# A change to a kernel

A Trainium2 kernel in Tile. Each change is traced through the code before it is run; then its result is given, and at the end why.

## The inputs

From the reference program:

~~~python
D_MODEL = 1024
BATCH = 1
SEQ = 512
DEPTH = 1
HEAD_DIM = 64
MEM_LEN = 256
NORM_EPS = 1e-6
NEG = -1e30
SCALE = HEAD_DIM ** -0.5
A_HEADS = 4
A_CONFIGS = ((128, 1), (512, 4), (2048, 16))
B_HEADS = 4
SB_BLOCK = 128
C_HEADS = 4
C_KV_HEADS = 2
C_WINDOW = 128
D_HEADS = 4
MOBA_BLOCK = 256
MOBA_TOPK = 3
MOBA_QCHUNK = 16
BAND_BLOCK = 128
REL_BUCKETS = 32
REL_MAX_DIST = 2048
A_BIAS_LO = 0
C_BIAS_LO = A_HEADS
D_BIAS_LO = A_HEADS + C_HEADS
REL_HEADS = A_HEADS + C_HEADS + D_HEADS
X_HEADS = 4
X_HEAD_DIM = 64
X_W = X_HEADS * X_HEAD_DIM
X_SCALE = X_HEAD_DIM ** -0.5
D_FF = 4 * D_MODEL
A_W = A_HEADS * HEAD_DIM
B_W = B_HEADS * HEAD_DIM
C_QW = C_HEADS * HEAD_DIM
C_KVW = C_KV_HEADS * HEAD_DIM
D_W = D_HEADS * HEAD_DIM
IN_WIDTH = 3 * A_W + 3 * B_W + C_QW + 2 * C_KVW + 3 * D_W
MIX_WIDTH = A_W + B_W + C_QW + D_W
DEPTH_2 = 2
CTX_LEN = 256
GRID_W = 64
A_WIDTH = 512
A_GROUPS = 4
CHUNK = 128
B_HEADS_2 = 8
B_QK_DIM = 64
B_V_DIM = 2 * B_QK_DIM
Q_BLOCK = 128
CONV_W = 3
def setup_inputs(seed=0):
    out = dict(first_inputs(seed))
    for name, value in second_inputs(seed + 1).items():
        if name != "x":
            out[name + "_2"] = value
    return out
def setup_inputs(seed=0):
    import zlib
    import numpy as np
    out = dict(_drawn_inputs(seed))
    spreads = {}
    factors = {'g_group': 3.155,
     'sinks': 8.0,
     'g_cross': 8.0,
     'g_mem': 8.0,
     'g_mlp': 3.232,
     'norm1_g_2': 4.537,
     'norm2_g_2': 19.636,
     'sgu_ln_g_2': 52.279,
     'sgu_b_2': 52.221,
     'q_norm_g_2': 31.46,
     'k_norm_g_2': 33.232,
     'lam_q1_2': 3.578,
     'lam_k1_2': 200.0,
     'lam_q2_2': 6.678,
     'lam_k2_2': 200.0,
     'subln_g_2': 200.0,
     'ffn_conv_b_2': 19.925}
    for name, (base, spread) in spreads.items():
        noise = np.random.default_rng([zlib.crc32(name.encode()), seed]).standard_normal(out[name].shape)
        drawn = base * np.exp(spread * noise) if base else spread * noise
        out[name] = __import__('jax').numpy.asarray(drawn.astype(out[name].dtype))
    for name, factor in factors.items():
        out[name] = (out[name] * factor).astype(out[name].dtype)
    return out
~~~

## The kernel

This version passes the check below. Parts that the changes do not touch are left out, as marked.

~~~python
import copy
import heapq
import math
from contextlib import ExitStack
import numpy as np
import concourse.bass as bass
import concourse.tile as tile
from concourse import mybir
F32 = mybir.dt.float32
F32R = mybir.dt.float32r
AF = mybir.ActivationFunctionType
ALU = mybir.AluOpType
AX = mybir.AxisListType
PSUM = bass.MemoryType.PSUM
DRAM = bass.MemoryType.DRAM
P = 128
D = 1024
KT = 8
S = 512
CT = 256
# ... lines 21 to 35 left out
        self.k, self.T, self.nt, self.which, self.wh = kern, T, T // P, which, None
class Kern:
    def __init__(self, tc, I, out, ctx):
        self.tc, self.nc, self.I, self.out, self.ctx = tc, tc.nc, I, out, ctx
# ... lines 40 to 42 left out
        self.chain, self.last_pe, self.spent = False, None, 0.0
        self.pe_log = []
    def nm(self, s):
        self.uid += 1
        return f"{s}_{self.uid}"
# ... lines 48 to 59 left out
    def load(self, dst, src, ahead=None):
# ... lines 61 to 69 left out
    def mm(self, out, lhsT, rhs, **k):
        self.spent += math.prod(out.shape[1:]) * self.c_mm * (1 if rhs.dtype == F32R else 4)
        return self.pe(self.nc.tensor.matmul(out, lhsT, rhs, **k))
    def tr(self, out, *a, **k):
        self.spent += math.prod(out.shape[1:]) * self.c_mm * 2
        return self.pe(self.nc.tensor.transpose(out, *a, **k))
    def after(self, delay, fn, res=(), need=()):
        flag = []
        self.seq += 1
        heapq.heappush(self.pend, (self.clock + delay, self.seq, fn, res, need, flag))
        return flag
# ... lines 81 to 97 left out
    def run(self, streams, share=None, chain=False, tune=None):
        self.clock, self.pend, self.chain, self.last_pe = 0.0, [], chain, None
# ... lines 100 to 104 left out
        done, wait, spent = [False] * n, [None] * n, [0.0] * n
# ... lines 106 to 124 left out
    def wchunk(self, st, src):
        nc = self.nc
        if len(src.shape) == 3:
            src = src.rearrange("p a b -> p (a b)")
        elif len(src.shape) == 4:
            src = src.rearrange("p a b c -> p (a b c)")
        total, F = src.shape[1], st.wF
        pieces = []
# ... lines 133 to 144 left out
    def proj_t(self, ps, W, X, off=0):
        mm = self.mm
# ... lines 147 to 152 left out
    def proj_ts(self, ps, W, X, off=0):
        mm = self.mm
# ... lines 155 to 162 left out
    def proj_x(self, ps, W, X, i, N):
        mm = self.mm
        sl = slice(i * P, (i + 1) * P)
# ... lines 166 to 175 left out
    def rstd_b(self, st, xs, width, mid=None):
        nc = self.nc
        T, nt, lt = st.T, st.nt, self.lat_us
# ... lines 179 to 208 left out
    def norm_hl(self, st, xs, width, gain, shift=None, mid=None):
        nc = self.nc
        lt = self.lat_us
        rb = yield from self.rstd_b(st, xs, width, mid)
        H = []
        for j, x in enumerate(xs):
# ... lines 215 to 221 left out
            else:
                nc.scalar.activation(hl[:, 0, :], t, AF.Identity, bias=shift(j), scale=1.0)
                nc.vector.scalar_tensor_tensor(hl[:, 1, :], t, shift(j), hl[:, 0, :].bitcast(F32),
                                               ALU.add, ALU.subtract)
            H.append(hl)
        yield self.pause(lt["nh"] * len(xs) * T_S(st))
        return H
    def square(self, st, sums, k, x, sl, j, scale=1.0):
# ... lines 230 to 232 left out
        for o in range(sl.start, sl.stop, w):
            q = acc[:, o:o + w] if j == 0 else st.th()
            nc.scalar.activation(q, x[:, o:o + w], AF.Square, scale=scale)
# ... lines 236 to 239 left out
    def norm_half(self, st, hf, sums, xs, H, gain, shift, r1=None):
        nc, lt = self.nc, self.lat_us
        w, nt = st.T // 2, st.nt // 2
        sl = slice(hf * w, hf * w + w)
        yield self.pause(lt["sq"] - 1.5)
        yield self.when(st.r_tp)
        ps = st.ps_tp()
        for k, (acc, *last) in enumerate(sums):
            for i in range(nt):
                c, o = 2 * (k * nt + i), i * P
                self.mm(ps[:, c:c + 2], acc[:, sl.start + o:sl.start + o + P], self.ones[:, :2], start=True, stop=False)
                self.mm(ps[:, c:c + 2], last[hf][:, o:o + P], self.ones[:, :2], start=False, stop=True)
        self.hold(st.r_tp, lt["tp"])
        two = len(sums) == 2
# ... lines 254 to 262 left out
        yield self.pause(lt["pow"])
        yield self.when(st.r_tp)
        pb = st.ps_tp()
        for i in range(nr):
            o = (i + nt) % nr if two else i
            self.mm(pb[:, i * P:(i + 1) * P], rs[:, o:o + 1].to_broadcast([P, P]), self.ident, start=True, stop=True)
        self.hold(st.r_tp, lt["nb"])
        for j, x in enumerate(xs):
            t = st.th()
            nc.vector.scalar_tensor_tensor(t, x[:, sl], gain(j), pb[:, :w], ALU.mult, ALU.mult)
            nc.scalar.activation(H[j][:, 0, sl], t, AF.Identity, bias=shift(j), scale=1.0)
            if j % 2:
                nc.scalar.activation(t, t, AF.Identity, bias=shift(j), scale=1.0)
                nc.gpsimd.tensor_tensor(H[j][:, 1, sl], t, H[j][:, 0, sl].bitcast(F32), op=ALU.subtract)
            else:
                nc.vector.scalar_tensor_tensor(H[j][:, 1, sl], t, shift(j), H[j][:, 0, sl].bitcast(F32),
                                               ALU.add, ALU.subtract)
            if two and j == 3:
                t = st.th()
                nc.scalar.activation(t, pb[:, w:2 * w], AF.Copy)
                nc.scalar.dma_start(r1[:, sl], t)
        yield
    def tail(self, st, X, weights, A, update, norm):
        T, w = st.T, st.T // 2
        for n in range(KT - st.keep):
            ps = st.ps_mm()
            self.proj_t(ps, weights(n), A)
            update(n, ps, slice(0, T))
            self.square(st, norm["sums"], 0, X[n], slice(0, T), n)
            yield
        Ws = [weights(n) for n in range(KT - st.keep, KT)]
        for hf in range(2):
            sl = slice(hf * w, hf * w + w)
            for n, W in zip(range(KT - st.keep, KT), Ws):
                ps = st.ps_mm()[:, :w]
                self.proj_t(ps, W, [a[:, :, sl] for a in A])
                update(n, ps, sl)
                self.square(st, norm["sums"], 0, X[n], sl, n)
                yield
            yield from self.norm_half(st, hf, xs=X, **norm)
    def consts(self):
        nc, I = self.nc, self.I
        cp = self.cpool = self.pool(self.ctx, "const")
        def load(name, shape, key=None, src=None):
            t = cp.tile(shape, F32, tag=name, name=name)
            self.load(t, I[key or name] if src is None else src)
# ... lines 309 to 316 stand in the diff
        nc.vector.memset(self.mhalf, -0.5)
        with self.tc.high_priority():
            self.gv1 = load("gv1", [P, 6, KT])
    def make_bias(self, st, ap):
        nc, I = self.nc, self.I
        rel = self.cload("rel", [32, 12])
        w = 640
        self.vec_d = self.dpool.tile([12, w], F32, tag="vec_d", name="vec_d")
        for a, b in ((0, 512), (512, w)):
# ... lines 326 to 329 left out
            ps = st.ps_mm()
# ... lines 331 to 339 left out
    def bias_turn(self, st, ap, r, width):
        t = ap.tile([P, 512], F32, tag="bias", bufs=2, name=self.nm("bias"))
        ps = st.ps_mm()
        self.mm(ps[:, :width], self.anti, r[:, :width], start=True, stop=True)
        self.nc.scalar.activation(t[:, :width], ps[:, :width], AF.Copy, scale=8.0)
        return t
    def block1_proj(self, st, es):
        nc, I = self.nc, self.I
        bp = self.b4pool
        lt = self.lat_us
# ... lines 350 to 353 left out
        with ExitStack() as e2:
# ... lines 355 to 358 left out
            for j in range(KT):
                x = xp.tile([P, S], F32, tag="x", bufs=8, name=self.nm("x"))
                hl = st.hl()
                with self.tc.high_priority():
                    self.load(x, I["xT"][:, j, :])
                    g = self.gv1[:, 0, j:j + 1]
                    nc.scalar.activation(hl[:, 0, :], x, AF.Copy, scale=g)
                    nc.vector.scalar_tensor_tensor(hl[:, 1, :], x, g, hl[:, 0, :].bitcast(F32), ALU.mult, ALU.subtract)
# ... lines 367 to 377 left out
        def stat():
            for i in range(4):
                for k, a in enumerate((acc, q)):
# ... lines 381 to 384 left out
            self.after(lt["pow"], spread, [(st.r_tp, lt["tp"] + 1.0)])
        def spread():
            pb = st.ps_tp()
            for i in range(4):
                self.mm(pb[:, i * P:(i + 1) * P], rs[:, i:i + 1].to_broadcast([P, P]), self.ident, start=True, stop=True)
            nc.scalar.activation(rb, pb, AF.Copy)
            spread_done.append(1)
        spread_done = []
        self.after(4.0, stat)
        yield
        def proj_pair(ci, scale=1.0):
            t = bp.tile([P, 2, 512], F32, tag="b4", bufs=6, name=self.nm("qk"))
            out = []
            for a in range(2):
                W = early.pop(ci + a, None) or self.wchunk(st, I["w1t"][ci + a])
                ps = st.ps_mm()
# ... lines 401 to 418 left out
        R = self.R = {}
# ... lines 420 to 427 left out
        tp = st.ps_tp()
# ... lines 429 to 441 left out
    def block1_attn(self, st, ap):
        nc, I = self.nc, self.I
        R, lt = self.R, self.lat_us
# ... lines 445 to 448 left out
        pair = {}
        def when(r):
            return lambda: r[0] <= self.clock
        def hold(r, us):
            r[0] = self.clock + us
            r.sort()
# ... lines 455 to 505 left out
        def softmax_head(m, t, q, k, v, off, T, width, sink=None):
# ... lines 507 to 509 left out
            pr = pair.setdefault((m, t), {})
            for i in range(4):
                lo = 0 if sink is None else max(i - 1, 0) * P
# ... lines 513 to 548 left out
        def stick_head(t, q, k, v, off):
# ... lines 550 to 552 left out
            pr = pair.setdefault((1, t), {})
# ... lines 554 to 638 left out
        qh = [(cq[:, h % 2, :], 64 * (h // 2)) for h in range(4)]
# ... lines 640 to 642 left out
    def block1_cross(self, st, ap):
        nc, I, lt = self.nc, self.I, self.lat_us
# ... lines 645 to 653 left out
        X = []
# ... lines 655 to 690 left out
        for hp in range(2):
            yt = st.ps_av()
            for h in (2 * hp, 2 * hp + 1):
                o = 64 * (h % 2)
                for i in range(4):
# ... lines 696 to 704 left out
                    nc.scalar.activation(s[:, :CT], ps[:, :CT], AF.Exp, bias=nm[:, 0:1], scale=1.0,
                                         accum_out=nm[:, 1:2])
# ... lines 707 to 721 left out
        self.X = X
    def block1_mlp(self, st):
        nc, I = self.nc, self.I
        L = self.lay[0]
        gg = self.small()
        g = lambda m: (lambda j: self.gv1[:, m, j:j + 1])
        X = self.X
        H = yield from self.norm_hl(st, X, D, g(4))
        yield
        lo = 0
# ... lines 732 to 758 left out
        st.X = X
        st.H = [st.hl() for _ in range(KT)]
# ... lines 761 to 764 left out
        nc, I = self.nc, self.I
# ... lines 766 to 792 left out
        nc.scalar.activation(th, cflat, AF.Tanh, scale=0.5)
# ... lines 794 to 798 left out
    def ada_tiles(self, l):
        cp, I, L = self.cpool, self.I, self.lay[l]
# ... lines 801 to 805 left out
    def ada(self, st, l, ap, n0=0, n1=24):
        nc, I = self.nc, self.I
        cp = self.cpool
# ... lines 809 to 811 left out
        L = self.lay[l]
        mod, adab, gn = L["mod"], L["adab"], L["gn"]
        for n in range(n0, n1):
# ... lines 815 to 823 left out
            row = ap.tile([P, 256], F32, tag="row", bufs=1, name=self.nm("row"))
            nc.scalar.activation(row, ps, AF.Copy)
            self.hold(st.r_mm, 1.0)
            yield
            yield self.pause(1.0)
            yield self.when(st.r_tp)
# ... lines 830 to 832 left out
            self.hold(st.r_tp, 0.8)
            nc.vector.tensor_tensor(mod[:, 2 * n:2 * n + 2, :], pm[:, :4].rearrange("p (b c) -> p b c", c=2),
                                    adab[:, 2 * n:2 * n + 2].unsqueeze(2).to_broadcast([P, 2, 2]), ALU.add)
            if n in (7, 19):
                key, gi, m = ("G1", 0, 1) if n == 7 else ("G2", 1, 4)
                nc.vector.scalar_tensor_tensor(L[key], mod[:, 8 * m:8 * m + 8, :], 1.0,
                                               gn[:, gi, :].unsqueeze(2).to_broadcast([P, KT, 2]), ALU.add, ALU.mult)
# ... lines 840 to 844 left out
    def layer_params(self, l):
        nc, I = self.nc, self.I
        cp = self.cpool
        L = self.lay[l]
        def bc(key, width, tag):
            t = cp.tile([P, width], F32, tag=tag, bufs=1, name=self.nm(tag))
            self.load(t, I[key][l:l + 1, :].to_broadcast([P, width]))
# ... lines 852 to 854 left out
        pr = self.mpool.tile([P, 2, 64], F32, tag="lampr", name=self.nm("lampr"))
        nc.vector.tensor_tensor(pr, lv[:, 0:2, :], lv[:, 2:4, :], ALU.mult)
        nc.vector.tensor_reduce(dd[:, 0:2], pr, AX.X, ALU.add)
        nc.scalar.activation(dd[:, 2:4], dd[:, 0:2], AF.Exp)
        nl = L["nlam"] = cp.tile([P, 1], F32, tag=f"nlam{l}", name=f"nlam{l}")
        nc.vector.tensor_tensor(nl, dd[:, 2:3], dd[:, 3:4], ALU.subtract)
# ... lines 861 to 868 left out
        lk = L["lnk"] = cp.tile([P, 1], F32, tag=f"lnk{l}", name=f"lnk{l}")
# ... lines 870 to 873 left out
        for nme, sc in (("q", 0.125), ("k", 1.0)):
            gt = bc(nme + "g", 64, f"{nme}g{l}")
            if sc != 1.0:
                nc.vector.tensor_scalar(gt, gt, sc, None, op0=ALU.mult)
# ... lines 878 to 881 left out
        L["cw"] = self.cload(f"cw{l}", [P, 4, 3], src=I["convw"][l])
        L["fcw"] = self.cload(f"fcw{l}", [P, 44, 3], src=I["ffncw"][l])
        L["fcb"] = self.cload(f"fcb{l}", [P, 44], src=I["ffncb"][l])
    def rope_params(self, l, ap):
        nc, I = self.nc, self.I
        L = self.lay[l]
        C = ap.tile([P, 4, 4, 64], F32, tag="rc", name=self.nm("rc"))
        Sn = ap.tile([P, 4, 4, 64], F32, tag="rs", name=self.nm("rs"))
        raw = [ap.tile([P, 4, 64], F32, tag="tk", bufs=4, name=self.nm("rr")) for _ in range(2)]
# ... lines 891 to 893 left out
        for g in range(4):
            gt = L["kg" if g < 2 else "qg"]
            nc.vector.tensor_tensor(C[:, :, g, :], raw[0], gt[:, None, :].to_broadcast([P, 4, 64]), ALU.mult)
            gw = gt.rearrange("p (a h f) -> p a h f", a=2, h=2)
            for hf in range(2):
                nc.vector.tensor_tensor(half(Sn[:, :, g, :])[:, :, :, hf, :], half(raw[1])[:, :, :, hf, :],
                                        gw[:, None, :, 1 - hf, :].to_broadcast([P, 4, 2, 16]), ALU.mult)
        L["rc"], L["rs"] = C, Sn
    def qk_tok(self, st, l, src, i, ap, gains=None):
        nc = self.nc
        L = self.lay[l]
        v4 = lambda t: t.rearrange("p (j d) -> p j d", j=4)
        tk = lambda nme: ap.tile([P, 256], F32, tag="tk", bufs=st.tkb, name=self.nm(nme))
        sq = tk("sq")
        nc.scalar.activation(sq, src, AF.Square)
        ss = self.small()
# ... lines 910 to 916 stand in the diff
            t2 = tk("t2")
            nc.vector.tensor_tensor(t1, src, L["rc"][:, i, :, :].rearrange("p g d -> p (g d)"), ALU.mult)
            a5 = lambda t: t.rearrange("p (j h f) -> p j h f", h=2, f=16)
            sn = L["rs"][:, i, :, :].rearrange("p g d -> p (g d)")
            for hf in range(2):
                nc.vector.tensor_tensor(a5(t2)[:, :, hf, :], a5(src)[:, :, 1 - hf, :], a5(sn)[:, :, hf, :], ALU.mult)
            nc.vector.tensor_tensor(t1, t1, t2, ALU.add)
        nc.vector.tensor_tensor(v4(t1), v4(t1), ss[:, 8:12].unsqueeze(2).to_broadcast([P, 4, 64]), ALU.mult)
        return t1
    def pause(self, us):
        t = self.clock + self.spent + us
        return lambda: self.clock >= t
    def when(self, r):
        return lambda: r[0] <= self.clock
    def hold(self, r, us):
        r[0] = self.clock + self.spent + us
        r.sort()
    def proj_tok(self, st, W, H, i, sinks):
        yield self.when(st.r_mm)
        ps = st.ps_mm()[:, :256]
        self.proj_x(ps, W, H, i, 256)
        w = 256 // len(sinks)
        for k, t in enumerate(sinks):
# ... lines 940 to 958 stand in the diff
                    yield lambda f=flags[-1 if i == 0 else max(-2, -len(flags))]: bool(f)
# ... lines 960 to 973 stand in the diff
            for i in range(nt):
                yield from self.proj_tok(st, W, H, i, [V[:, i, :]])
            for hh in range(2):
                nc.scalar.dma_start(self.vd[l][2 * c + hh], V[:, :, hh * P:(hh + 1) * P])
        yield lambda: bool(flags[-1])
    def attention(self, st, l, H, ap):
        nc, I = self.nc, self.I
        L, lt = self.lay[l], self.lat_us
        T, nt = st.T, st.nt
        lat = st.which == 0
# ... lines 984 to 1000 stand in the diff
            V = {}
            for h in range(8):
# ... lines 1003 to 1038 stand in the diff
                    if h > 0:
                        yield lambda h=h: bool(G[h - 2]["done"])
                    for k in range(2):
                        V = G[h + k]["V"] = ap.tile([P, nkt, P], F32, tag="V", bufs=3, name=self.nm("V"))
                        if lat:
                            self.load(V[:, nt:, :], vd[h + k])
                    W = self.wchunk(st, I["winv"][l, 10 + h // 2])
# ... lines 1046 to 1052 left out
        def attend():
            for h in range(8):
                g = G[h]
                yield lambda g=g: len(g["f"]) == nt and all(g["f"]) and "ready" in g
                t0 = self.clock + lt["tp"]
                yield lambda t0=t0: self.clock >= t0
# ... lines 1059 to 1088 stand in the diff
            at, turned, vf, pv = [], [], [], vflags[-1]
            def turn(b, w):
                if b == 0:
                    at.append(ap.tile([P, nkt, P], F32, tag="at", bufs=st.atb, name=self.nm("at")))
                tp = st.ps_tp()
                for j in range(w):
                    self.tr(tp[:, j * P:(j + 1) * P], p0[:, (b + j) * P:(b + j + 1) * P], self.ident)
                nc.scalar.activation(at[0][:, b:b + w, :], tp[:, :w * P].rearrange("p (j t) -> p j t", t=P), AF.Copy)
                if b + w < nkt:
                    self.after(0, lambda: turn(b + w, min(4, nkt - b - w)), [(st.r_tp, lt["tp"])])
                else:
                    turned.append(1)
                    self.after(lt["at"], lambda: (values(), vf.append(1)), [(st.r_av, lt["av"] if i == nt - 1 else 0)],
                               [pv, ysl] if i == nt - 1 else [pv])
            def values():
                if i == 0:
                    g["o"] = st.ps_av()
                for j in range(nkt):
                    self.mm(g["o"][:, sl], at[0][:, j, :], g["V"][:, j, :], start=j == 0, stop=j == nkt - 1)
                st.r_at[-1] = self.clock
# ... lines 1109 to 1112 left out
            def sub_norm():
                o, sm = g["o"], self.small()
                y = ap.tile([P, T], F32, tag="sl", bufs=1, name=self.nm("ysl"))
                for m in range(nt):
                    ms = slice(m * P, (m + 1) * P)
                    nc.scalar.activation(y[:, ms], o[:, ms], AF.Square, accum_out=sm[:, m:m + 1])
                nc.vector.tensor_tensor(dh[:, 4:4 + nt], dh[:, :nt], dh[:, :nt], ALU.mult)
                nc.vector.tensor_scalar(dh[:, 4:4 + nt], dh[:, 4:4 + nt], EPS, 1e-37, op0=ALU.mult, op1=ALU.max)
                nc.vector.scalar_tensor_tensor(sm[:, 4:4 + nt], sm[:, :nt], 1.0 / P, dh[:, 4:4 + nt], ALU.mult, ALU.add)
                nc.gpsimd.tensor_tensor(sm[:, 8:8 + nt], sm[:, 4:4 + nt], self.mhalf[:, :nt], op=ALU.pow)
                nc.vector.tensor_tensor(dh[:, 8:8 + nt], dh[:, :nt], sm[:, 8:8 + nt], ALU.mult)
                nc.vector.scalar_tensor_tensor(sm[:, 12:12 + nt], dh[:, 8:8 + nt], 2.0 ** -60.5, sm[:, 8:8 + nt],
                                               ALU.is_gt, ALU.mult)
                for m in range(nt):
                    ms = slice(m * P, (m + 1) * P)
                    nc.vector.scalar_tensor_tensor(y[:, ms], o[:, ms], sm[:, 12 + m:13 + m], L["gsub"], ALU.mult, ALU.mult)
                def turn_y():
                    tp = st.ps_tp()
                    for m in range(nt):
                        self.tr(tp[:, m * P:(m + 1) * P], y[:, m * P:(m + 1) * P], self.ident)
                    nc.scalar.activation(y, tp[:, :T], AF.Copy)
                    nc.scalar.dma_start(st.yd[:, h, :], y)
                    g["end"].append(1)
                self.after(lt["sub"], turn_y, [(st.r_tp, lt["tp"])])
            self.after(lt["soft"], lambda: turn(0, min(4, nkt)), [(st.r_tp, lt["tp"]), (st.r_at, NEVER)], [turns[-1]])
# ... lines 1138 to 1143 left out
    def gelu2(self, st, pool, ps, out, n):
# ... lines 1145 to 1149 left out
        nc.scalar.activation(a, a, AF.Tanh, scale=GELU_C)
        nc.vector.scalar_tensor_tensor(out, a, 1.0, ps, ALU.add, ALU.mult)
    def take(self, st, n):
        def f():
            if st.r_mm[0] > self.clock:
                return False
            st.r_mm[0] = self.clock + 24 * n * self.c_mm * self.lat_us["tkf"] + self.lat_us["tk"]
# ... lines 1157 to 1159 left out
    def mixer_a(self, st, l, H, mp, sp):
        nc, I = self.nc, self.I
        T, nt = st.T, st.nt
        def tl(tag, bufs, shape=None, dt=F32, pool=mp):
            return pool.tile(shape or [P, T], dt, tag=tag, bufs=bufs, name=self.nm(tag))
# ... lines 1165 to 1172 left out
        self.load(sgub, I["sgub"][l:l + 1, :].to_broadcast([P, 512]))
# ... lines 1174 to 1215 left out
        nc, I = self.nc, self.I
        T = st.T
# ... lines 1218 to 1245 left out
        nc, I = self.nc, self.I
        T = st.T
# ... lines 1248 to 1265 left out
    def mixer_sum(self, st, l, H, M):
        nc, I = self.nc, self.I
        L = self.lay[l]
        T, w = st.T, st.which
# ... lines 1270 to 1305 left out
    def mixer_b(self, st, l, H, M):
        nc, I = self.nc, self.I
        L = self.lay[l]
        T, w = st.T, st.which
        Mh = yield from self.mixer_sum(st, l, H, M)
        yield lambda: L["done"] >= 12
        X = []
# ... lines 1313 to 1321 left out
        st.X = X
    def dense_tail(self, st, l, Mh):
        nc, I = self.nc, self.I
        L = self.lay[l]
        T = st.T
        mod = lambda L, o: (lambda j: L["mod"][:, o + j, 0:1])
        with ExitStack() as es:
# ... lines 1329 to 1353 left out
            for hf in range(2):
                sl = slice(hf * (T // 2), (hf + 1) * (T // 2))
# ... lines 1356 to 1358 left out
            lo = 0
            for k, G in enumerate((7, 8, 7)):
# ... lines 1361 to 1386 left out
                else:
                    for n in range(KT):
                        ps = st.ps_mm()
                        self.proj_t(ps, down(n), hid)
                        add("hg2")(n, ps, slice(0, T))
                        yield
                lo += G
        st.X = X
    def short_conv(self, L, ci, u, ps, T):
        nc = self.nc
        nc.scalar.activation(u, ps, AF.Identity, bias=L["fcb"][:, ci:ci + 1], scale=L["fcw"][:, ci, 1:2])
        nc.vector.scalar_tensor_tensor(u[:, 1:], ps[:, :T - 1], L["fcw"][:, ci, 0:1], u[:, 1:], ALU.mult, ALU.add)
        nc.vector.scalar_tensor_tensor(u[:, :T - 1], ps[:, 1:], L["fcw"][:, ci, 2:3], u[:, :T - 1], ALU.mult, ALU.add)
    def ffn(self, st, l):
        nc, I = self.nc, self.I
        L = self.lay[l]
        T, w = st.T, st.which
        X = st.X
# ... lines 1405 to 1407 left out
        with ExitStack() as es:
            fp = self.pool(es, "ffn", side=st.side)
            lo = 0
            for G in (8, 7, 7):
                hid = []
                for n in range(lo, lo + G):
                    uv = []
                    for b in range(2):
                        ci = n + 22 * b
                        ps = st.ps_mm()[:, :T]
# ... lines 1418 to 1423 left out
                    nc.scalar.activation(th, uv[0], AF.Tanh, scale=0.5)
# ... lines 1425 to 1429 left out
                for n in range(KT):
                    hl = self.wchunk(st, I["wdown"][l, n, :, lo:lo + G, :])
                    ps = st.ps_mm()[:, :T]
# ... lines 1433 to 1435 left out
                lo += G
    def layer_norm1(self, st, l):
        nc = self.nc
        L = self.lay[l]
# ... lines 1440 to 1442 left out
        st.H = yield from self.norm_hl(st, st.X, D, lambda j: L["G1"][:, j, w:w + 1], lambda j: L["mod"][:, j, w:w + 1])
        yield
parts_cost = {0: (86.25, 18.0), 1: (75.6, 44.82, 75.0, 114.0, 23.0), 2: (420.0, 272.0, 73.6)}
def build(tc, I, out, parts=("b1", "ctx", "l0", "l1"), dbg=None):
    nc = tc.nc
    with ExitStack() as ctx:
# ... lines 1449 to 1451 left out
        K.kd = [[K.dpool.tile([P, 2, CT], F32, tag=f"kd{l}{h}", name=f"kd{l}{h}") for h in range(8)] for l in range(2)]
# ... lines 1453 to 1455 left out
        K.load(K.sink, I["sinks"].to_broadcast([P, 4]))
# ... lines 1457 to 1463 left out
        lat = Stream(K, S, 0)
        cs = Stream(K, CT, 1)
        lat.side, cs.side = "left", "right"
        lat.xd = K.dpool.tile([P, KT, S], F32, tag="xd", name="xd")
        lat.yd = K.dpool.tile([P, KT, S], F32, tag="yd", name="yd")
        cs.yd = K.dpool.tile([P, KT, CT], F32, tag="ydc", name="ydc")
        cs.xd = K.dpool.tile([P, KT, CT], F32, tag="xdc", name="xdc")
# ... lines 1471 to 1476 stand in the diff
        K.r1d = K.dpool.tile([P, S], F32, tag="r1d", name="r1d")
        lat.keep = 4
        def lat_tmp(es, halves=False, bufs=2):
            tq = K.pool(es, "tmp")
            if halves:
                lat.acc = lambda: tq.tile([P, S], F32, tag="acc", bufs=1, name=K.nm("acc"))
# ... lines 1483 to 1491 left out
        def psum(es, tag, bufs, w=512):
            pool = K.pool(es, tag, PSUM)
            return lambda: pool.tile([P, w], F32, tag=tag, bufs=bufs, name=K.nm(tag))
        def resources(mm, tp, av, pair):
            lat.r_at, cs.r_at = [0.0] * lat.atb, [0.0] * cs.atb
            K.res = [[0.0] * n for n in (mm, tp, av, pair)] + [lat.r_at, cs.r_at]
            lat.r_mm, lat.r_tp, lat.r_av, lat.r_pair = K.res[:4]
            cs.r_mm, cs.r_tp, cs.r_av, cs.r_pair = lat.r_mm, lat.r_tp, lat.r_av, lat.r_mm
        with ExitStack() as p1:
            cs.pool = cs.wpool = K.pool(p1, "cp", side="right")
            cs.wtag, cs.wbufs, cs.wF = "cw", (3, 4), 512
            cs.x = lambda: cs.pool.tile([P, CT], F32, tag="cx", bufs=8, name=K.nm("cx"))
            cs.hl = lambda: cs.pool.tile([P, 2, CT], F32R, tag="chl", bufs=8, name=K.nm("chl"))
            cs.tmp = lambda sh: cs.pool.tile(sh, F32, tag="ctmp", bufs=2, name=K.nm("ctmp"))
            K.mpool = K.pool(p1, "mem", side="right")
            lat.ps_tp, lat.ps_mm, lat.ps_av = psum(p1, "tp", 2), psum(p1, "mm", 4), psum(p1, "av", 2)
            cs.ps_mm, cs.ps_tp, cs.ps_av, cs.ps_pair = lat.ps_mm, lat.ps_tp, lat.ps_av, lat.ps_mm
            resources(4, 2, 2, 1)
            K.started = False
            def fill_a(ap):
                yield lambda: K.started
                yield from K.ada(cs, 0, ap, 0, 8)
                K.layer_params(0)
                yield from K.mem_kv(cs)
                cs.X = []
                for j in range(KT):
                    x = cs.x()
                    K.load(x, I["ctxT"][:, j, :])
                    cs.X.append(x)
                yield from K.layer_norm1(cs, 0)
            def fill_b(fil, mp, ea, M):
                Y = yield from K.mixer_c(fil, 0, cs.H, mp)
                yield from K.mixer_gate(fil, 0, cs.H, mp, M, 2, Y)
                yield lambda: K.lay[0]["done"] >= split[0] and (not split[1] or (K.lay[1] or {}).get("done", 0) >= split[1])
                ea.close()
                with ExitStack() as es:
                    Y = yield from K.mixer_a(fil, 0, cs.H, mp, K.pool(es, "sguc", side="right"))
                yield from K.mixer_gate(fil, 0, cs.H, mp, M, 0, Y)
            def fill_c(M):
                yield from K.mixer_b(cs, 0, cs.H, M)
                yield from K.ffn(cs, 0)
                yield lambda: "cw" in (K.lay[1] or {})
                yield from K.layer_norm1(cs, 1)
                turn = [0]
                def wh():
                    turn[0] += 1
                    if turn[0] % 6 < 4:
                        return cs.pool.tile([P, 2, 512], F32R, tag="cwh", bufs=4, name=K.nm("wh"))
                    t = K.apool.tile([P, 1024], F32, tag="adr", bufs=cs.adb, name=K.nm("wh"))
                    return t.bitcast(F32R).rearrange("p (a b) -> p a b", a=2)
                cs.wh = wh
                with ExitStack() as es:
                    yield from K.keys_values(cs, 1, cs.H, K.pool(es, "kv", side="right"))
                cs.wh = None
            split = [24, 0]
            def ada_b(ap):
                yield from K.ada(cs, 0, ap, 8, split[0])
                if split[1]:
                    yield from K.ada(cs, 1, ap, 0, split[1])
            def ada_c(ap):
                K.apool = ap
                if split[0] < 24:
                    yield from K.ada(cs, 0, ap, split[0], 24)
                yield from K.ada(cs, 1, ap, split[1])
# ... lines 1556 to 1558 left out
            with ExitStack() as pa:
                K.b4pool = K.pool(pa, "b4")
                with ExitStack() as pw:
                    lat_hl(pw)
                    lat_tmp(pw, bufs=5)
                    lat_w(pw, 1024, (3, 3))
                    seg([K.block1_proj(lat, pa), fill_a(K.pool(pw, "ada", side="right"))], True)
                with ExitStack() as pt:
# ... lines 1567 to 1572 left out
                    if full:
                        fil = copy.copy(cs)
                        mp = K.pool(pt, "mixc", side="right")
                        fil.wpool, fil.wtag = mp, "fw"
                        streams += K.attention(cs, 0, cs.H, K.pool(pt, "attc", side="right"))
# ... lines 1578 to 1593 left out
        if "l0" in parts:
# ... lines 1595 to 1601 left out
                yield from K.mixer_gate(fil, l, lat.H, mp, M, 2, Y)
            def dense(M):
                Mh = yield from K.mixer_sum(lat, l, lat.H, M)
                yield from K.dense_tail(lat, l, Mh)
            for l in range(2):
                if f"l{l}" not in parts:
# ... lines 1608 to 1616 stand in the diff
                    fw = fil.wpool
                    with ExitStack() as pt:
                        sp = K.pool(pt, "sgu", side="right")
                        fil.wpool, fil.wbufs = sp, (3, 5)
                        K.run([sgu(mp, sp, Y)], tune=3)
                    fil.wpool, fil.wbufs = fw, (2, 4)
                    lat_w(pw, 512, (2, 5))
                    seg([*K.attention(lat, l, lat.H, K.pool(pw, "attn")), rest(mp, Y, M)], True)
                with ExitStack() as pw:
                    lat_w(pw, 1024, (2, 7))
                    lat_tmp(pw, True)
                    lat.ps_tp, lat.ps_mm = psum(pw, "tp", 2), psum(pw, "mm", 4)
# ... lines 1629 to 1633 left out
def _tile_t(w):
    k, n = w.shape
    return w.reshape(k // P, P, n // P, P).transpose(2, 1, 0, 3)
def _tile_x(w, c):
    k, n = w.shape
    return w.reshape(k // P, P, n // c, c).transpose(2, 1, 0, 3)
def _vec(g):
    return np.moveaxis(g.reshape(g.shape[:-1] + (-1, P)), -1, 0)
def prepare(inp):
# ... lines 1643 to 1690 left out
    o["ident"] = np.eye(P, dtype=f)
# ... lines 1692 to 1725 left out
    arrays, I = {}, {}
    for name, v in arrs.items():
        arrays[f"in_{name}_dram"] = v
        I[name] = nc.dram_tensor(f"in_{name}_dram", v.shape, F32, kind="ExternalInput").ap()
# ... lines 1730 to 1735 left out
~~~

## The check

Each version is built for the chip and then run in the instruction-level simulator with its race detector on. The run must end, and the outputs must be finite and agree with the reference within bounds. A version can fail by a data race, a semaphore race, a deadlock, NaN or inf, wrong values, a read of memory that it has not written, or a refusal by the build. The simulator fills memory that was never written with NaN and refuses most reads of bytes that still belong to an earlier tile. Tile gives a tile its slot at its first write; tiles of one tag take their slots in the order in which the code first writes them, while other ready work may be reordered; a deadlock over slots is found when the kernel is built.

## Change 1, to the kernel above

~~~diff
--- before.py
+++ after.py
@@ -309,8 +309,6 @@
             return t
         self.cload = load
         self.ident = load("ident", [P, P])
-        self.identr = cp.tile([P, P], F32R, tag="identr", name="identr")
-        nc.vector.tensor_copy(self.identr, self.ident)
         self.ones = cp.tile([P, P], F32, tag="ones", name="ones")
         nc.vector.memset(self.ones, 1.0)
         self.mhalf = cp.tile([P, 16], F32, tag="mhalf", name="mhalf")
@@ -910,7 +908,7 @@
         nc.vector.tensor_reduce(ss[:, 0:4], v4(sq), AX.X, ALU.add)
         nc.vector.tensor_scalar(ss[:, 4:8], ss[:, 0:4], 1.0 / 64, EPS, op0=ALU.mult, op1=ALU.add)
         nc.gpsimd.tensor_tensor(ss[:, 8:12], ss[:, 4:8], self.mhalf[:, 0:4], op=ALU.pow)
-        t1 = tk("t1")
+        t1 = ap.tile([P, 256], F32, tag="t1", bufs=st.t1b, name=self.nm("t1"))
         if gains is not None:
             nc.vector.tensor_tensor(v4(t1), v4(src), gains, ALU.mult)
         else:
@@ -940,19 +938,22 @@
             self.nc.scalar.activation(t, ps[:, k * w:(k + 1) * w], AF.Copy)
         self.hold(st.r_mm, self.lat_us["mm"])
         yield
-    def turn4(self, st, srcs):
+    def turn_split(self, st, src, hi, lo):
+        nc = self.nc
+        n = src.shape[1] // P
         tp = st.ps_tp()
-        for j, x in enumerate(srcs):
-            self.mm(tp[:, j * P:(j + 1) * P], x.rearrange("p a d -> p (a d)"), self.identr, start=True, stop=True)
-        return tp[:, :len(srcs) * P].rearrange("p (j t) -> p j t", t=P)
+        for j in range(n):
+            self.tr(tp[:, j * P:(j + 1) * P], src[:, j * P:(j + 1) * P], self.ident)
+        t = tp[:, :n * P].rearrange("p (j t) -> p j t", t=P)
+        nc.scalar.activation(hi, t, AF.Copy)
+        nc.vector.tensor_tensor(lo, t, hi.bitcast(F32), ALU.subtract)
     def keys_values(self, st, l, H, ap):
         nc, I = self.nc, self.I
         T, nt, lt = st.T, st.nt, self.lat_us
-        v4 = lambda t: t.rearrange("p (j d) -> p j d", j=4)
         gains = self.lay[l]["kg"][:, None, :].to_broadcast([P, 4, 64])
         flags = []
         for c in range(4):
-            KS = ap.tile([P, 4, T], F32R, tag="KS", bufs=1, name=self.nm("KS"))
+            KS = ap.tile([P, 2, 2, T], F32R, tag="KS", bufs=1, name=self.nm("KS"))
             W = self.wchunk(st, I["wk1"][c])
             for i in range(nt):
                 if flags:
@@ -960,14 +961,12 @@
                 t = ap.tile([P, 256], F32, tag="ts", bufs=2, name=self.nm("ts"))
                 yield from self.proj_tok(st, W, H, i, [t])
                 t = self.qk_tok(st, l, t, i, ap, gains)
-                kp = ap.tile([P, 4, 2, 64], F32R, tag="kp", bufs=3, name=self.nm("kp"))
-                nc.vector.tensor_copy(kp[:, :, 0, :], v4(t))
-                nc.vector.tensor_tensor(kp[:, :, 1, :], v4(t), kp[:, :, 0, :].bitcast(F32), ALU.subtract)
-                def later(kp=kp, i=i, KS=KS, c=c):
-                    nc.scalar.activation(KS[:, :, i * P:(i + 1) * P], self.turn4(st, [kp[:, j] for j in range(4)]), AF.Copy)
+                def later(t=t, i=i, KS=KS, c=c):
+                    sl = slice(i * P, (i + 1) * P)
+                    self.turn_split(st, t, KS[:, 0, :, sl], KS[:, 1, :, sl])
                     if i == nt - 1:
                         for hh in range(2):
-                            nc.scalar.dma_start(self.kd[l][2 * c + hh], KS[:, 2 * hh:2 * hh + 2, :].bitcast(F32))
+                            nc.scalar.dma_start(self.kd[l][2 * c + hh], KS[:, :, hh, :].bitcast(F32))
                 flags.append(self.after(lt["qk"], later, [(st.r_tp, lt["tp"])]))
             V = ap.tile([P, nt, 256], F32, tag="V", bufs=2, name=self.nm("V"))
             W = self.wchunk(st, I["winv"][l, 10 + c])
@@ -984,17 +983,10 @@
         nk = T + CT if lat else T
         nkt = nk // P
         kd, vd = self.kd[l], self.vd[l]
-        v4 = lambda t: t.rearrange("p (j d) -> p j d", j=4)
         if lat:
             self.rope_params(l, ap)
         gains = None if lat else L["kqg"]
-        pieces = []
-        for a in range(2):
-            u = 0
-            while u < nk:
-                w = min(512 - (a * nk + u) % 512, nk - u)
-                pieces.append((a, u, w))
-                u += w
+        order = [(k, u, min(512, nk - u), a) for k in range(3) for u in range(0, nk, 512) for a in range(2)]
         G = [dict(f=[], scored=[], done=[], end=[]) for _ in range(8)]
         def project():
             flags = []
@@ -1003,36 +995,22 @@
                 g = G[h]
                 if h > 1:
                     yield lambda h=h: bool(G[h - 2]["scored"])
-                KS = g["KS"] = ap.tile([P, 2, nk], F32R, tag="KS", bufs=2, name=self.nm("KS"))
-                QH = g["QH"] = ap.tile([P, 2, T], F32R, tag="QH", bufs=2, name=self.nm("QH"))
-                QL = g["QL"] = ap.tile([P, 2, T], F32R, tag="QL", bufs=2, name=self.nm("QL"))
+                KQ = g["KQ"] = ap.tile([P, 2, 2, nk], F32R, tag="KQ", bufs=2, name=self.nm("KQ"))
                 if lat:
-                    nc.gpsimd.dma_start(KS[:, :, T:], kd[h])
+                    nc.gpsimd.dma_start(KQ[:, :, 0, T:], kd[h])
                 W = self.wchunk(st, I["winv"][l, 2 + h])
                 for i in range(nt):
                     if len(flags) >= st.tpb:
                         yield lambda f=flags[-st.tpb]: bool(f)
                     t = ap.tile([P, 256], F32, tag="ts", bufs=st.tsb, name=self.nm("ts"))
                     yield from self.proj_tok(st, W, H, i, [t])
-                    t = v4(self.qk_tok(st, l, t, i, ap, gains))
-                    kp, qh, ql = (ap.tile([P, 2, 2, 64], F32R, tag="tp", bufs=3 * st.tpb, name=self.nm(x))
-                                  for x in ("kp", "qh", "ql"))
-                    dup = t[:, 2:4, None, :].to_broadcast([P, 2, 2, 64])
-                    nc.vector.tensor_copy(kp[:, :, 0, :], t[:, 0:2, :])
-                    nc.vector.tensor_copy(qh, dup)
-                    nc.vector.tensor_tensor(kp[:, :, 1, :], t[:, 0:2, :], kp[:, :, 0, :].bitcast(F32), ALU.subtract)
-                    nc.vector.tensor_tensor(ql, dup, qh.bitcast(F32), ALU.subtract)
-                    sl = slice(i * P, (i + 1) * P)
-                    def hi(kp=kp, qh=qh, sl=sl, KS=KS, QH=QH):
-                        tp = self.turn4(st, [kp[:, 0], kp[:, 1], qh[:, 0], qh[:, 1]])
-                        nc.scalar.activation(KS[:, :, sl], tp[:, 0:2, :], AF.Copy)
-                        nc.scalar.activation(QH[:, :, sl], tp[:, 2:4, :], AF.Copy)
-                    def lo(ql=ql, sl=sl, i=i, KS=KS, QL=QL, h=h):
-                        nc.scalar.activation(QL[:, :, sl], self.turn4(st, [ql[:, 0], ql[:, 1]]), AF.Copy)
+                    t = self.qk_tok(st, l, t, i, ap, gains)
+                    def later(t=t, i=i, KQ=KQ, h=h):
+                        sl = slice(i * P, (i + 1) * P)
+                        self.turn_split(st, t, KQ[:, 0, :, sl], KQ[:, 1, :, sl])
                         if not lat and i == nt - 1:
-                            nc.scalar.dma_start(kd[h], KS.bitcast(F32))
-                    f = self.after(lt["qk"], hi, [(st.r_tp, lt["tp"] + lt["tph"])])
-                    f = self.after(lt["qk"], lo, [(st.r_tp, lt["tp"])], [f])
+                            nc.scalar.dma_start(kd[h], KQ[:, :, 0, :].bitcast(F32))
+                    f = self.after(lt["qk"], later, [(st.r_tp, lt["tp"] + lt["tph"])])
                     flags.append(f)
                     g["f"].append(f)
                 if h % 2 == 0:
@@ -1059,30 +1037,40 @@
                 for i in range(nt):
                     if len(turns) > st.ppb - 2:
                         yield lambda f=turns[2 - st.ppb]: bool(f)
-                    yield self.when(st.r_pair)
+                    yield (lambda: sum(t <= self.clock for t in st.r_pair) > 1 - lat)
                     turns.append(unit(h, i, g))
-                    self.hold(st.r_pair, lt["pair"] * nk / 768)
+                    for _ in range(2 - lat):
+                        self.hold(st.r_pair, lt["pair"] * nk / 768)
                     yield
                 g["scored"].append(1)
             yield lambda: all(g["end"] for g in G)
         def unit(h, i, g):
             sl = slice(i * P, (i + 1) * P)
-            KS, QH, QL = g["KS"], g["QH"], g["QL"]
+            KQ = g["KQ"]
             if i == 0:
                 g["dh"] = self.small()
             dh, sm = g["dh"], self.small()
-            sc = st.ps_pair()
-            for a, u, w in pieces:
-                dst = sc[:, a * nk + u:a * nk + u + w]
-                self.mm(dst, QH[:, a, sl], KS[:, a, u:u + w], start=True, stop=False)
-                self.mm(dst, QL[:, a, sl], KS[:, a, u:u + w], start=False, stop=True)
-            nc.vector.tensor_reduce(sm[:, 0:2], sc[:, :2 * nk].rearrange("p (a k) -> p a k", a=2), AX.X, ALU.max,
-                                    negate=True)
+            if lat:
+                pr = st.ps_pair()
+                pr = pr.rearrange("p (a k) -> p a k", a=2)[:, :, :nk]
+                sc = [pr[:, 0, :], pr[:, 1, :]]
+            else:
+                sc = [st.ps_pair()[:, :nk] for _ in range(2)]
+            spent = self.spent
+            for k, u, w, a in order:
+                r = slice(64 * a, 64 * a + 64)
+                self.mm(sc[a][:, u:u + w], KQ[r, k // 2, 1, sl], KQ[r, k % 2, 0, u:u + w], start=k == 0, stop=k == 2)
+            self.spent = (spent + self.spent) / 2
+            if lat:
+                nc.vector.tensor_reduce(sm[:, 0:2], pr, AX.X, ALU.max, negate=True)
+            else:
+                for a in range(2):
+                    nc.vector.tensor_reduce(sm[:, a:a + 1], sc[a], AX.X, ALU.max, negate=True)
             nc.vector.tensor_tensor(sm[:, 0:1], sm[:, 0:1], L["lnk"], ALU.add)
             p0 = ap.tile([P, nk], F32, tag="pp", bufs=st.ppb, name=self.nm("p0"))
             p1 = ap.tile([P, nk], F32, tag="pp", bufs=st.ppb, name=self.nm("p1"))
-            nc.scalar.activation(p0, sc[:, :nk], AF.Exp, bias=sm[:, 0:1], scale=1.0, accum_out=dh[:, i:i + 1])
-            nc.scalar.activation(p1, sc[:, nk:2 * nk], AF.Exp, bias=sm[:, 1:2], scale=1.0, accum_out=sm[:, 2:3])
+            nc.scalar.activation(p0, sc[0], AF.Exp, bias=sm[:, 0:1], scale=1.0, accum_out=dh[:, i:i + 1])
+            nc.scalar.activation(p1, sc[1], AF.Exp, bias=sm[:, 1:2], scale=1.0, accum_out=sm[:, 2:3])
             nc.vector.reciprocal(sm[:, 3:4], sm[:, 2:3])
             nc.vector.scalar_tensor_tensor(sm[:, 4:5], dh[:, i:i + 1], L["nlam"], sm[:, 3:4], ALU.mult, ALU.mult)
             nc.vector.scalar_tensor_tensor(p0, p1, sm[:, 4:5], p0, ALU.mult, ALU.add)
@@ -1471,6 +1459,7 @@
         lat.atb, lat.tkb, lat.tsb, lat.tpb, lat.ppb, lat.fub, lat.fhb, lat.gtb, lat.ub, lat.y4b = 1, 4, 3, 3, 4, 8, 10, 8, 3, 4
         cs.atb, cs.tkb, cs.tsb, cs.tpb, cs.ppb, cs.fub, cs.fhb, cs.gtb, cs.ub, cs.y4b = 1, 4, 2, 2, 3, 6, 8, 3, 3, 4
         lat.pb, lat.yb, cs.adb = 4, 3, 2
+        lat.t1b, cs.t1b = 4, 3
         def lat_hl(es):
             hp = K.pool(es, "hl")
             lat.hl = lambda: hp.tile([P, 2, S], F32R, tag="hl", bufs=8, name=K.nm("hl"))
@@ -1608,9 +1597,9 @@
                     continue
                 M, Y = [], []
                 with ExitStack() as pw:
-                    lat.ps_pair, lat.ps_mm = psum(pw, "pair", 1, 1536), psum(pw, "mm", 3)
+                    lat.ps_pair, lat.ps_mm = psum(pw, "pair", 1, 2048), psum(pw, "mm", 2)
                     lat.ps_tp, lat.ps_av = psum(pw, "tp", 1), psum(pw, "av", 1)
-                    resources(3, 1, 1, 1)
+                    resources(2, 1, 1, 1)
                     fil.ps_mm, fil.r_mm = lat.ps_mm, lat.r_mm
                     fil.wpool, fil.wtag, fil.wbufs, fil.wF = K.pool(pw, "fw", side="right"), "fw", (2, 4), 512
                     mp = K.pool(pw, "mixac", side="right")
~~~

### Trace

1. The diff, hunk by hunk.
- `consts`: `identr` and its VectorE copy are removed.
- `qk_tok`: `t1` moves from tag "tk" to tag "t1" with `bufs=st.t1b`.
- `turn4` becomes `turn_split`: PE transposes into "tp", a ScalarE copy to `hi`, a VectorE subtract to `lo`.
- `keys_values`: `KS` becomes [P,2,2,T] (hi/lo, head, token). `kp` is removed. The `kd` store reads `KS[:, :, hh, :]`.
- `attention`: `pieces` becomes `order`; `v4` is removed.
- `project`: `KS`/`QH`/`QL` merge into `KQ` [P,2,2,nk] (hi/lo, k/q, key). One `later` replaces `hi` and `lo`.
- `attend`: the context stream asks for and holds two `r_pair` entries.
- `unit`: three K=64 matmuls per head half `a`, on partitions 0-63 or 64-127; new `sc` views.
- `build`: `t1b` = 4 and 3; "pair" grows from 1536 to 2048 columns; "mm" drops from 3 to 2 banks.

2. Removed names. Is `identr` or a removed `v4` still used? In the printed lines `identr` appears only in `turn4`, and `v4` in the two functions only in deleted lines. `qk_tok` defines its own `v4`. The omitted lines cannot be checked.

3. `turn_split` operands. `src` is `t1`, [128,256] F32, so n = 2 and the transposes write `tp[:, 0:128]` and `tp[:, 128:256]` in fp32, inside one bank. ScalarE may read PSUM and write SBUF. `tensor_tensor(lo, t, hi.bitcast(F32))` has one PSUM input and one SBUF input; the Trainium skill ("PSUM — Partial Sum Buffer") allows VectorE at most one PSUM tensor input. ScalarE and VectorE both read the "tp" bank, which would collide if concurrent, but `lo` reads `hi`, so the subtract follows the copy's completion.

4. Layout and the `kd` round trip. In `project`, `t1` groups 0,1 are keys and 2,3 queries (`"kg" if g < 2 else "qg"`). Transpose j=0 gives partitions 0-63 = k0 and 64-127 = k1; j=1 gives q0, q1. Hence `KQ[r, hl, 0]` is key a and `KQ[r, hl, 1]` is query a. The context store is `KQ[:, :, 0, :]`, shape [P,2,256], matching `kd` [P,2,CT]. In `keys_values`, columns 128·hh hold the groups 2hh, 2hh+1 that the old store sent to head 2c+hh, so `KS[:, :, hh, :]` is [P, hi/lo, 256] in the same layout. The load `KQ[:, :, 0, T:]` covers columns 512-767; F32 to F32R is a cast and is issued from GpSimd. `KQ[:, :, 1, 512:]` is never written, and queries are read only at `sl` < 512, so no unwritten byte is read.

5. Arithmetic. k=0 gives Qhi·Khi, k=1 gives `k//2`=0, `k%2`=1, Qhi·Klo, and k=2 gives Qlo·Khi. The old form also held Qlo·Klo. That term is the product of two rounding residuals, second order in the F32R rounding error, and too small to move the scores.

6. Context stream, nk = 256. `sc` is two separate "mm" tiles, one bank each. `order` gives (0,0,256,0), (0,0,256,1), (1,…), (2,…). Row tile 0 writes one bank and row tile 64 another, each with `start` once at k=0. The pool there has 4 "mm" slots, and both tiles are released by the reduce and Exp in the same `unit`. This path holds.

7. Latent stream, nk = 768: where do the views fall? `pr` is [P,2048] fp32, four banks of 512 columns. `rearrange(a=2)` gives k = 1024, so a=0 starts at column 0 and a=1 at column 1024. The trips for k=0:
- (u=0, w=512, a=0): columns 0-511, bank 0.
- (0, 512, a=1): columns 1024-1535, bank 2.
- (512, 256, a=0): columns 512-767, bank 1.
- (512, 256, a=1): columns 1536-1791, bank 3.
k=1 and the last trip k=2 repeat these four targets. No output crosses a bank boundary. Each bank gets one `start=True`, so no group clears another's written-bits.

8. Row tiles. `KQ[0:64]` and `KQ[64:128]` are different row tiles, and the Trainium skill ("PSUM — Partial Sum Buffer") states that two row tiles must not write one bank at once. Within one `unit`, row tile 0 owns banks 0,1 and row tile 64 owns banks 2,3, per step 7; the 2048 width secures that. `lhsT` and `rhs` start on the same partition through the shared `r`. What of neighbours on PE? The next `unit` reuses the slot only after the reduce and both Exps. Neighbouring full-array matmuls write "mm", "tp" and "av", other tiles. In the context stream a slot that changes from one row tile to the other is first released by its readers.

9. Reads of `pr`. `tensor_reduce(sm[:, 0:2], pr, …)` reads [P,2,768] with step 1024, i.e. columns 0-767 and 1024-1791, exactly the written ones; the gaps 768-1023 and 1792-2047 are cut by `[:, :, :nk]`. The Exps read `sc[0]` and `sc[1]` after the reduce through `sm[:, 0:1]` and `sm[:, 1:2]`, so VectorE and ScalarE do not overlap on these banks.

10. PSUM total in the latent segment: pair 4 + mm 2 + tp 1 + av 1 = 8 banks, equal to the old 3+3+1+1. It fits exactly.

11. Two "mm" slots: can a deadlock form? `proj_tok` takes a tile, writes it and emits its readers before any yield. `sgu` and `rest` share the tag, and `take(st, n)` touches only `r_mm[0]`, one entry. The bodies of `mixer_a`, `mixer_c` and `mixer_gate` are left out. The printed lines show no holder of three "mm" tiles.

12. Lifetime of `t1`. It now lives until the deferred `later`. In `project` the gate `flags[-st.tpb]` leaves at most 2 pending (latent, tpb 3) or 1 (context, tpb 2) when a new `t1` is written: 3 live of 4, and 2 of 3. In `keys_values` the gate uses `flags[-1]` at i=0 and `max(-2, -len(flags))` = -1 or -2 at i=1, so at most 2 are live of 3. "tk" loses one user and keeps 4 slots.

13. `KQ` slots. `bufs=2`, and head h is gated on `G[h - 2]["scored"]`, after all matmul readers of that slot are emitted; the gate is unchanged. With `KS` at `bufs=1`, the i=0 gate puts the previous store ahead of the next first write. In `attend`, `1 - lat` is 0 or 1; the context `r_pair` is `r_mm` with 4 entries and finite holds in the printed lines, so two become free.

14. SBUF per partition. Latent: old KS 12 + QH 8 + QL 8 + tp 9 = 37 KiB, new KQ 24 + t1 4 = 28 KiB. Context attention: old 4+4+4+6 = 18 KiB, new 8+3 = 11 KiB. `keys_values`: `KS` stays 4096 bytes, `kp` 6 KiB gives way to `t1` 3 KiB. Every pool shrinks.

15. Weighing. No printed line yields a certain fault. The possible ones, in order met: a slot deadlock on the two "mm" banks from omitted mixer code, then a bank conflict report between row tiles. The riskiest new access is the interleaved K=64 matmul pair into one PSUM tile, closed by `psum(pw, "pair", 1, 2048)` with the a=2 split, which gives each row tile its own banks. The forecast is a pass.

Verdict before the run: it passes the check (chance of passing: 70 in 100).

### Result

The version passed the check.

## Why change 1 passed

A near version failed with a data race:

~~~text
PsumBankConflict: PSUM bank conflict (core 0): PE WRITE(pair_3060_16108) and the earlier PE WRITE(pair_3060_16108) both use PSUM bank 1, partitions 0-31, and nothing orders them: the earlier instruction is PE instruction #8588 and engine PE is only synchronized with PE instructions through #8560. PSUM collision: two Tensor Engine matmuls from different row tiles (stationary operands at SBUF partitions 64 and 0, tiling mode 64x128) write the same PSUM bank quadrant (partitions 0-127 and 0-127) without ordering. The PE array runs different row tiles of one tiling mode concurrently; on trn2 this is NRT error 1004 (PSUM_COLLISION) at 4 or more fp32 columns per matmul and silently wrong sums at 1 [cut]
~~~

From that version to this one:

~~~diff
--- before.py
+++ after.py
@@ -987,9 +987,5 @@
             self.rope_params(l, ap)
         gains = None if lat else L["kqg"]
-        if lat:
-            order = [(1, 0, 256, 0), (0, 0, 512, 0), (1, 0, 256, 1), (1, 0, 256, 2), (0, 0, 512, 1), (1, 256, 512, 0),
-                     (0, 0, 512, 2), (1, 256, 512, 1), (0, 512, 256, 0), (0, 512, 256, 1), (1, 256, 512, 2), (0, 512, 256, 2)]
-        else:
-            order = [(a, 0, nk, k) for k in range(3) for a in range(2)]
+        order = [(k, u, min(512, nk - u), a) for k in range(3) for u in range(0, nk, 512) for a in range(2)]
         G = [dict(f=[], scored=[], done=[], end=[]) for _ in range(8)]
         def project():
@@ -1057,14 +1053,15 @@
             if lat:
                 pr = st.ps_pair()
-                sc = [pr[:, :nk], pr[:, nk:2 * nk]]
+                pr = pr.rearrange("p (a k) -> p a k", a=2)[:, :, :nk]
+                sc = [pr[:, 0, :], pr[:, 1, :]]
             else:
                 sc = [st.ps_pair()[:, :nk] for _ in range(2)]
             spent = self.spent
-            for a, u, w, k in order:
+            for k, u, w, a in order:
                 r = slice(64 * a, 64 * a + 64)
                 self.mm(sc[a][:, u:u + w], KQ[r, k // 2, 1, sl], KQ[r, k % 2, 0, u:u + w], start=k == 0, stop=k == 2)
             self.spent = (spent + self.spent) / 2
             if lat:
-                nc.vector.tensor_reduce(sm[:, 0:2], pr[:, :2 * nk].rearrange("p (a k) -> p a k", a=2), AX.X, ALU.max, negate=True)
+                nc.vector.tensor_reduce(sm[:, 0:2], pr, AX.X, ALU.max, negate=True)
             else:
                 for a in range(2):
@@ -1601,7 +1598,7 @@
                 M, Y = [], []
                 with ExitStack() as pw:
-                    lat.ps_pair, lat.ps_mm = psum(pw, "pair", 1, 1536), psum(pw, "mm", 3)
+                    lat.ps_pair, lat.ps_mm = psum(pw, "pair", 1, 2048), psum(pw, "mm", 2)
                     lat.ps_tp, lat.ps_av = psum(pw, "tp", 1), psum(pw, "av", 1)
-                    resources(3, 1, 1, 1)
+                    resources(2, 1, 1, 1)
                     fil.ps_mm, fil.r_mm = lat.ps_mm, lat.r_mm
                     fil.wpool, fil.wtag, fil.wbufs, fil.wF = K.pool(pw, "fw", side="right"), "fw", (2, 4), 512
~~~

The exposed place is the latent `unit`, where K=64 matmuls from SBUF partitions 0-63 and 64-127 write one PSUM tile. The deciding rule is in the Trainium skill ("PSUM — Partial Sum Buffer"): two row tiles must not write one bank and quadrant at once. The message agrees and adds that nothing ordered the two matmuls.

The near version kept 1536 columns with `sc = [pr[:, :nk], pr[:, nk:2 * nk]]`. With nk = 768, half 0 covers columns 0-767 and half 1 covers 768-1535, so the tile's second bank (512-1023) holds both. Its `order` entries `(1, 0, 256, k)` write 768-1023 from partition 64, and `(0, 512, 256, k)` write 512-767 from partition 0. These are likely the pair behind "PSUM bank 1" and "partitions 64 and 0". The hand-made `order` put four matmuls between the two groups, but queue order alone did not satisfy the check.

Here `psum(pw, "pair", 1, 2048)` and `rearrange("p (a k) -> p a k", a=2)[:, :, :nk]` start half 1 at column 1024. Row tile 0 owns banks 0-1 and row tile 64 owns banks 2-3. Cutting "mm" to 2 keeps the total at 4+2+1+1 = 8 banks.

The original kernel shared that bank safely because its score matmuls used all 128 partitions, one row tile. Behaviour on the chip: not run.

The trace in hindsight. One count in step 1 holds only in part: three matmuls per head half is right for the context stream, but the latent stream issues six, three for each of its two key ranges. Steps 7 and 8 decided it: the four targets start at columns 0, 1024, 512 and 1536, so each row tile has its own banks, and the near version shows the conflict this prevents.

The result settles both doubts of step 15 for this check: two "mm" slots cause no deadlock, and no row-tile conflict is reported.

Steps 2 and 11 rested on left-out lines; in step 11, "touches only `r_mm[0]`" covers a `take` whose end is not printed. Step 5's "too small to move the scores" had no number behind it; the pass confirms it for these inputs only.

To carry over. When a change splits a 128-row matmul into row tiles (operands starting at partitions 0 and 64) that write one PSUM tile, map every output range to its 512-column bank and confirm that no bank and quadrant receives writes from two row tiles of one tiling mode without ordering; spacing them apart in program order did not pass the check.
